# A change to a kernel

A Trainium2 kernel in Tile. Each change is traced through the code before it is run; then its result is given, and at the end why.

## The inputs

From the reference program:

~~~python
D_MODEL = 1024
BATCH = 1
SEQ = 256
DEPTH = 4
CTX_LEN = 256
GRID_W = 64
N_DIR = 2
NORM_EPS = 1e-6
HG_HEADS = 4
HG_HEAD_K = 128
HG_HEAD_V = 128
HG_WIDTH = HG_HEADS * HG_HEAD_V
HG_CHUNK = 32
HG_COLS = 5 * HG_WIDTH
RW_HEADS = 8
RW_HEAD = 64
RW_WIDTH = RW_HEADS * RW_HEAD
RW_DECAY_LORA = 64
RW_AAA_LORA = 64
RW_GATE_LORA = 128
RW_GN_EPS = 64e-5
RW_SPLITS = [RW_WIDTH, 2 * RW_WIDTH, 3 * RW_WIDTH,
             3 * RW_WIDTH + N_DIR * RW_DECAY_LORA,
             3 * RW_WIDTH + N_DIR * (RW_DECAY_LORA + RW_AAA_LORA)]
RW_COLS = RW_SPLITS[-1] + RW_GATE_LORA
IN_COLS = HG_COLS + RW_COLS + 2 * D_MODEL
FFN_HIDDEN = -((-8 * D_MODEL) // (3 * 256)) * 256
kernel_name = "hgrn2_rwkv7_gated_hybrid_dit"
_drawn_inputs = setup_inputs
def setup_inputs(seed: int = 0) -> dict:
    key = jax.random.key(seed)
    ks = jax.random.split(key, 26)
    D, L = D_MODEL, DEPTH
    nrm = lambda k, shape, s: jax.random.normal(k, shape, jnp.float32) * s
    return {
        "x": nrm(ks[0], (BATCH, SEQ, D), 1.0),
        "c": nrm(ks[1], (BATCH, D), 1.0),
        "ctx": nrm(ks[2], (BATCH, CTX_LEN, D), 1.0),
        "c_ctx": nrm(ks[3], (D,), 1.0),
        "ada_w": nrm(ks[4], (L, D, 6 * D), 0.5 * D ** -0.5),
        "ada_b": nrm(ks[5], (L, 6 * D), 0.02),
        "norm_g": 1.0 + nrm(ks[6], (L, 4, D), 0.05),
        "w_in": nrm(ks[7], (L, D, IN_COLS), D ** -0.5),
        "hg_lb_logits": 1.0 + nrm(ks[8], (L, N_DIR, HG_WIDTH), 0.5),
        "hg_norm_g": 1.0 + nrm(ks[9], (L, HG_HEAD_V), 0.05),
        "rw_mu": jax.random.uniform(ks[10], (L, RW_COLS), jnp.float32, 0.0, 1.0),
        "rw_w0": jax.random.uniform(ks[11], (L, N_DIR, RW_WIDTH), jnp.float32, -4.0, 0.0),
        "rw_w2": nrm(ks[12], (L, N_DIR, RW_DECAY_LORA, RW_WIDTH), 0.5 * RW_DECAY_LORA ** -0.5),
        "rw_a0": nrm(ks[13], (L, N_DIR, RW_WIDTH), 0.3),
        "rw_a2": nrm(ks[14], (L, N_DIR, RW_AAA_LORA, RW_WIDTH), 0.5 * RW_AAA_LORA ** -0.5),
        "rw_g2": nrm(ks[15], (L, RW_GATE_LORA, RW_WIDTH), RW_GATE_LORA ** -0.5),
        "rw_kk": 0.85 + nrm(ks[16], (L, RW_WIDTH), 0.05),
        "rw_ka": 1.0 + nrm(ks[17], (L, RW_WIDTH), 0.05),
        "rw_rk": nrm(ks[18], (L, RW_HEADS, RW_HEAD), 0.1),
        "rw_gn_g": 1.0 + nrm(ks[19], (L, RW_WIDTH), 0.05),
        "rw_gn_b": nrm(ks[20], (L, RW_WIDTH), 0.02),
        "proj_a": nrm(ks[21], (L, HG_WIDTH, D), HG_WIDTH ** -0.5),
        "proj_b": nrm(ks[22], (L, RW_WIDTH, D), RW_WIDTH ** -0.5),
        "w_out": nrm(ks[23], (L, D, D), D ** -0.5),
        "ffn_w1": nrm(ks[24], (L, D, 2 * FFN_HIDDEN), D ** -0.5),
        "ffn_w2": nrm(ks[25], (L, FFN_HIDDEN, D), FFN_HIDDEN ** -0.5),
    }
def setup_inputs(seed=0):
    import zlib
    import numpy as np
    out = dict(_drawn_inputs(seed))
    spreads = {}
    factors = {'hg_lb_logits': 5.977, 'rw_kk': 3.449, 'rw_gn_g': 3.192, 'rw_gn_b': 7.022}
    for name, (base, spread) in spreads.items():
        noise = np.random.default_rng([zlib.crc32(name.encode()), seed]).standard_normal(out[name].shape)
        drawn = base * np.exp(spread * noise) if base else spread * noise
        out[name] = jnp.asarray(drawn.astype(out[name].dtype))
    for name, factor in factors.items():
        out[name] = (out[name] * factor).astype(out[name].dtype)
    return out
~~~

## The kernel

This version passes the check below. Parts that the changes do not touch are left out, as marked.

~~~python
import heapq
from contextlib import ExitStack, contextmanager
import numpy as np
import concourse.bass as bass
import concourse.tile as tile
from concourse import mybir
F32 = mybir.dt.float32
F32R = mybir.dt.float32r
U8 = mybir.dt.uint8
AF = mybir.ActivationFunctionType
ALU = mybir.AluOpType
PSUM = bass.MemoryType.PSUM
P = 128
D = 1024
NK = 8
T = 512
SEQ = 256
CTX = 256
GW = 64
EPS = 1e-6
GN_EPS = 64e-5
FFN = 2816
NF = FFN // P
IN_COLS = 6528
HG0, RW0, GT0 = 0, 2560, 4480
C = 64
NCH = T // C
EC = float(np.exp(-0.5))
LN2 = float(np.log(2.0))
V_NG, V_AB, V_HG, V_MU, V_W0, V_A0, V_KK, V_KA, V_RK, V_GG, V_GB, NV = (
    0, 32, 80, 81, 96, 104, 112, 116, 120, 124, 128, 132)
PAR = (
    dict(ps=(7, 46.8, 55, 71), pg=1.1, pn=6.3, pc=87.2, pz=185.1,
         hs=(37, 101, 193, 247), hn=28.2, hl=23.9, gs=52.2, gd=53.8),
    dict(ps=(2, 96.8, 165.6, 261), pg=5.4, pn=14.5, pc=160.8, pz=94.6,
         hs=(33, 180, 10, 328), hn=32.1, hl=22.8, gs=8.4, gd=67.2),
)
BIAS = (
    dict(P=0, Z=-10000.0, C=21000.0, H=0, G=-477000.0, A=0),
    dict(P=0, Z=10000.0, C=738000.0, H=2000.0, G=-53000.0, A=-20000.0),
)
PSB = dict(p=4, s=2, c=1, g=1)
ZT = ("wd", "ad", "gd", "rv", "bv", "he", "hX", "hY")
FT = (("SC", 8, 1), ("AR", 4, 1), ("BKT", 4, 1), ("UV", 4, 1), ("X8a", 4, 1), ("X8b", 4, 1), ("S", 2, 1), ("BK", 2, 1),
      ("X4c", 2, 1), ("SS", 2, 1), ("HA", 2, 2), ("HB", 2, 2))
WA = ("hq", "hq", "SF", "PB")
KB = 4
MA = 3
XE = (0, 0, 0, 1, 1, 0, 0, 0)
NPL = (4, 4)
NTL = (2, 1)
EA = (1, 1)
BN = (1, 0)
PN = (0, 0, 0, 0, 0, 0, 0, 0)
LO = (2, 0, 2, 1)
ADA = (0.96, 0.58)
WRB, WSB = 4, 3
B2 = ("HA", "HB", "hq")
DMA_RATE = 300.0
DMA_LAG = 1900.0
LOOK = {('pe', False): 30, ('act', False): 126, ('vec', False): 95, ('pool', False): 0, ('dma', False): 0,
        ('pe', True): 30, ('act', True): 0, ('vec', True): 30, ('pool', True): 0, ('dma', True): 0}
MAXLOOK = 200
WINDOW, COLD = 4096 / 1.2, (0.39, 0.87)
def bias_of(bias, kind):
    return bias[kind[1]].get(kind[0], 0.0) if kind else 0.0
def isc(kind):
    return kind is not None and kind[0] == "C"
class Node:
    head = tail = 0.0
    def __init__(self, engs, calls, preds, costs, load, kind):
        self.engs, self.calls, self.preds, self.costs, self.load, self.kind = engs, calls, preds, costs, load, kind
class Plan:
    ENG = ("pe", "act", "vec", "pool", "dma")
    def __init__(self, nc, tc):
        self.tc, self.nodes, self.tiles, self.tags, self.gang, self.kind = tc, [], {}, {}, None, None
        self.share = 1.0
        self.eng = dict(zip(self.ENG, (nc.tensor, nc.scalar, nc.vector, nc.gpsimd, nc.sync)))
        for name in self.ENG:
            setattr(self, name, Recorder(self, (name,)))
        self.any = Recorder(self, ("vec", "pool"))
    def lo(self, i):
        return self.vec if LO[i] == 2 else self.any if LO[i] else self.pool
    def tile(self, pool, shape, dt, tag, bufs, name):
        if not tag:
            t = pool.tile(shape, dt, name=name)
            self.tiles[t.tensor.name] = ([], [], ())
            return t
        t = pool.tile(shape, dt, tag=tag, name=name, bufs=bufs)
        held = self.tags.setdefault((id(pool), tag), [])
        held.append(t.tensor.name)
        old = self.tiles.pop(held.pop(0)) if len(held) > bufs else ([], [])
        self.tiles[t.tensor.name] = ([], [], {x for x, _ in old[0] + old[1]})
        return t
    @staticmethod
    def region(a):
        ap, off = a.ap, a.offset
        sp = str(a.space)
        if sp.endswith(bass.MemoryType.PSUM):
            return 0, 128, 0, 1
        if sp.endswith("SB"):
            row, n = ap[0]
            p0, off, rest = off // row, off % row, ap[1:]
        else:
            p0, n, rest = 0, 1, ap
        lo = off + sum(min(0, s * (c - 1)) for s, c in rest)
        hi = off + sum(max(0, s * (c - 1)) for s, c in rest) + 1
        return p0, p0 + n, lo, hi
    def together(self, share=1.0):
        @contextmanager
        def group():
            self.gang, self.share = -1, share
            yield
            self.gang, self.share = None, 1.0
        return group()
    def add(self, engs, name, args, kw):
        aps = [x for x in list(args) + list(kw.values()) if hasattr(x, "start_partition")]
        out = kw["out"] if "out" in kw else args[0]
        join = self.gang is not None and self.gang >= 0
        n = self.gang if join else len(self.nodes)
        if self.gang is not None:
            self.gang = n
        preds = set()
        for a in aps:
            if a.tensor.name not in self.tiles:
                assert str(a.space).endswith(bass.MemoryType.DRAM), a.tensor.name
                continue
            writes, reads, before = self.tiles[a.tensor.name]
            r = self.region(a)
            preds.update(x for x, q in (writes + reads if a is out else writes)
                         if q[0] < r[1] and r[0] < q[1] and q[2] < r[3] and r[2] < q[3])
            if a is out:
                preds.update(before)
                for k in (writes, reads):
                    k[:] = [(x, q) for x, q in k
                            if not (r[0] <= q[0] and q[1] <= r[1] and r[2] <= q[2] and q[3] <= r[3])]
                writes.append((n, r))
            else:
                reads.append((n, r))
        preds.discard(n)
        b = 4
        for s, c in out.ap:
            b *= c
        costs = [self.cost(e, name, out, args, kw) * self.share for e in engs]
        if join:
            x = self.nodes[n]
            x.calls.append((name, args, kw))
            x.preds |= preds
            x.costs[0] += costs[0]
        else:
            load = b / DMA_RATE if engs[0] == "dma" else 0.0
            if engs[0] == "pe":
                load = args[1].ap[0][1] / P * (0.37 if out.start_partition() and out.shape[0] <= C else 1.0)
            self.nodes.append(Node(engs, [(name, args, kw)], preds, costs, load, self.kind))
        if engs[0] == "pe":
            x, m = self.nodes[n], 1
            for s, c in args[1].ap[1:]:
                m *= c
            if not join:
                x.head = 0.0 if name == "transpose" else m / 1.2
            x.tail = m / 1.2 if m == b // (4 * out.ap[0][1]) and m <= C else 1e9
    @staticmethod
    def cost(eng, name, out, args, kw):
# ... lines 164 to 171 left out
        if eng == "pe":
# ... lines 173 to 176 left out
            if name == "transpose":
                return max(m / 1.2, 107.0)
            if args[1].dtype == F32R:
                return max(n / 2.4, m / 1.2) + 2.5
            if m == n and m <= 64:
                return (0.9 if out.start_partition() else 1.75) * m
            n = 2 * n / 2.4 * (0.44 if n == 512 and out.ap[0][1] == 32 else 1.0)
            return 2 * (max(n, m / 1.2) + 2.5)
        if eng == "act":
            return (51.0 if psum else 93.0) + n * 0.833 + 93.0 * bool(ptr)
        if eng == "vec":
            if name == "memset":
                return n * 1.05
            two = name in ("tensor_scalar", "tensor_copy") and not psum
            return 67.0 + n * (0.53 if two else 1.042) + 61.0 * ptr
        if name == "memset":
            return 35.0 + 0.833 * n
        if name == "tensor_scalar":
            if ptr:
                return 686.0
            ops = str(kw["op0"]) + str(kw.get("op1"))
            return 176.0 + n * (0.8 + (1.7 if "mi" in ops or "max" in ops else 0.0)
                                + (1.66 if kw.get("op1") is not None and "mi" in ops else 0.0))
        return 150.0 + 2.1 * n
    LAG = dict(pe=dict(pe=0.0, act=240.0, vec=240.0, pool=240.0, dma=300.0),
               act=dict(pe=230.0, act=145.0, vec=143.0, pool=170.0, dma=200.0),
               vec=dict(pe=245.0, act=130.0, vec=127.0, pool=130.0, dma=200.0),
               pool=dict(pe=205.0, act=72.0, vec=156.0, pool=97.0, dma=200.0))
    def schedule(self):
        nodes = self.nodes
        N = len(nodes)
        succ = [[] for _ in range(N)]
        need = [0] * N
        for i, x in enumerate(nodes):
            need[i] = len(x.preds)
            for p in x.preds:
                succ[p].append(i)
        rank = [0.0] * N
        for i in range(N - 1, -1, -1):
            x = nodes[i]
            lag = self.LAG.get(x.engs[0])
            m = 0.0
            for s in succ[i]:
                v = rank[s] + (lag[nodes[s].engs[0]] if lag else DMA_LAG + x.load)
                if v > m:
                    m = v
            rank[i] = m + x.costs[0]
        rank = [r + bias_of(BIAS, x.kind) for r, x in zip(rank, nodes)]
        ready = {e: [] for e in self.ENG}
        later = {e: [] for e in self.ENG}
        free = {e: 0.0 for e in self.ENG}
        when = [0.0] * N
        on = [None] * N
        bus = 0.0
        edge, busy, cold = WINDOW, 0.0, True
        tail = 1e9
        def release(i):
            for e in nodes[i].engs:
                heapq.heappush(later[e], (when[i], i))
        for i in range(N):
            if not need[i]:
                release(i)
        order = []
        while len(order) < N:
            best = None
            for e in self.ENG:
                while ready[e] and on[ready[e][0][1]]:
                    heapq.heappop(ready[e])
                while later[e] and on[later[e][0][1]]:
                    heapq.heappop(later[e])
                if ready[e]:
                    t = free[e]
                elif later[e]:
                    t = max(free[e], later[e][0][0])
                else:
                    continue
                if best is None or t < best[0]:
                    best = (t, e)
            t, e = best
            while later[e] and later[e][0][0] <= t:
                _, i = heapq.heappop(later[e])
                if not on[i]:
                    heapq.heappush(ready[e], (-rank[i], i))
            if ready[e] and later[e] and later[e][0][0] <= t + MAXLOOK:
                r0 = -ready[e][0][0]
                m = min((x for x in later[e] if x[0] <= t + MAXLOOK and rank[x[1]] > r0 + 2000.0 and not on[x[1]]
                         and x[0] <= t + LOOK[e, isc(nodes[x[1]].kind)]), default=None)
                if m is not None and m[0] + 1e-6 < t + nodes[ready[e][0][1]].costs[0]:
                    free[e] = m[0]
                    continue
            _, i = heapq.heappop(ready[e])
            x = nodes[i]
            on[i] = e
            c = x.costs[x.engs.index(e)]
            if e == "pe":
                if t <= free[e]:
                    c += max(0.0, x.head - tail)
                tail = x.tail
                while t >= edge:
                    cold = busy < (COLD[1] if cold else COLD[0]) * WINDOW
                    busy = max(0.0, free[e] - edge) if free[e] > edge else 0.0
                    edge += WINDOW
                if cold:
                    c *= 2.0
                busy += (min(t + c, edge) - t) * x.load
            end = t + c
            free[e] = end
            order.append((t, i))
            if e == "dma":
                bus = max(bus, t) + x.load
            for s in succ[i]:
                r = bus + DMA_LAG if e == "dma" else end + self.LAG[e][nodes[s].engs[0]]
                if r > when[s]:
                    when[s] = r
                need[s] -= 1
                if not need[s]:
                    release(s)
        order.sort()
        self.when, self.on = order, on
        return max(free.values())
    def emit(self):
        self.schedule()
        with self.tc.manual_schedule():
            for _, i in self.when:
                for name, args, kw in self.nodes[i].calls:
                    getattr(self.eng[self.on[i]], name)(*args, **kw)
class Recorder:
    def __init__(self, plan, engs):
        self.plan, self.engs = plan, engs
    def __getattr__(self, op):
        return lambda *a, **k: self.plan.add(self.engs, op, a, k)
def body(ctx, tc, xT, cc, ada_w, w_in, rw_lo, rw_g2, proj_a, proj_b, w_out, ffn_w1, ffn_w2,
         vecs, lbl, c_id, c_bo, c_sc, c_hg, c_sh, out, depth=4):
    nc = tc.nc
    plan = Plan(nc, tc)
    vec, act, pool, pe, dma = plan.vec, plan.act, plan.pool, plan.pe, plan.dma
    cst = ctx.enter_context(tc.tile_pool(name="cst", bufs=1))
    prm = ctx.enter_context(tc.tile_pool(name="prm", bufs=1))
    wrp = ctx.enter_context(tc.tile_pool(name="wrp", bufs=1))
    wsp = ctx.enter_context(tc.tile_pool(name="wsp", bufs=1))
    hp = ctx.enter_context(tc.tile_pool(name="hp", bufs=1))
    sp = ctx.enter_context(tc.tile_pool(name="sp", bufs=1))
    pss = ctx.enter_context(tc.tile_pool(name="pss", bufs=1, space=PSUM))
    drp = ctx.enter_context(tc.tile_pool(name="drp", bufs=1, space=bass.MemoryType.DRAM))
    ld = mybir.InstLoadActFuncSet(name=nc.get_next_instruction_name(), act_func_set_id=6,
                                  engine=mybir.EngineType.Activation, ins=[], outs=[])
    nc.scalar.add_instruction(ld)
    def st(tag, shape, dt=F32, bufs=1):
        return plan.tile(sp, shape, dt, tag, 2 if tag in B2 else bufs, tag)
    def const(ap, dt=F32, name=None):
        t = plan.tile(cst, list(ap.shape), dt, None, 1, name)
        dma.dma_start(t, ap)
        return t
    ident = const(c_id, name="ident")
    bones = plan.tile(cst, [P, P], F32R, None, 1, "bones")
    bof = st("BK", [P, P])
    dma.dma_start(bof, c_bo)
    vec.tensor_copy(bones, bof)
    scm = plan.tile(cst, [P, P], mybir.dt.bfloat16, None, 1, "scm")
    scf = st("UV", [P, P])
    dma.dma_start(scf, c_sc)
    vec.tensor_copy(scm, scf)
    shm = const(c_sh, name="shm")
    rmk = plan.tile(cst, [P, T], mybir.dt.bfloat16, None, 1, "rmk")
    vec.memset(rmk, 1.0)
    vec.memset(rmk[:, 0:T:C], 0.0)
    ones = plan.tile(cst, [P, P], F32R, None, 1, "ones")
    onef = st("X4c", [P, P])
    vec.memset(onef, 1.0)
    vec.tensor_copy(ones, onef)
    def sps(tag="s"):
        return plan.tile(pss, [P, 512], F32, tag, PSB[tag], tag + "_ps")
    hgf = st("SS", [P, 6, C])
    dma.dma_start(hgf, c_hg)
    hgm = plan.tile(cst, [P, 6, C], U8, None, 1, "hgm")
    vec.tensor_copy(hgm, hgf)
    def load_x(src, t0):
        xs = st("XS", [P, NK, T])
        dma.dma_start(xs[:, :, t0:T], src[:, t0:T].rearrange("(k p) t -> p k t", p=P))
        return xs
    xs = load_x(xT, 0)
    xd = xT
    cpad = st("ep", [P, NK, 64])
    cs0, cs1, cpad = cpad[:, :, 32:34], cpad[:, :, 34:36], cpad[:, :, 0:32]
    dma.dma_start(cs0, cc)
    cvec = plan.tile(cst, [P, NK, 2], F32, None, 1, "cvec")
    vec.memset(cpad, 0.0)
    act.activation(cs1, cs0, AF.Exp, scale=-1.0)
    pool.tensor_scalar(out=cs1, in0=cs1, scalar1=1e18, scalar2=None, op0=ALU.min)
    act.activation(cs1, cs1, AF.Ln, bias=1.0)
    act.activation(cs1, cs1, AF.Exp, scale=-1.0)
    vec.tensor_tensor(out=cvec, in0=cs0, in1=cs1, op=ALU.mult)
    vec.tensor_copy(cpad[:, :, 0:2], cvec)
    lbx = st("S", [P, 12, 4, 8])
    lbt = lbx[:, 0]
    dma.dma_start(lbt, lbl)
    mx, sm = lbx[:, 1, 0, :], lbx[:, 1, 1, :]
    vec.tensor_tensor(out=mx, in0=lbt[:, 0, :], in1=lbt[:, 1, :], op=ALU.max)
    vec.tensor_tensor(out=mx, in0=mx, in1=lbt[:, 2, :], op=ALU.max)
    vec.tensor_tensor(out=mx, in0=mx, in1=lbt[:, 3, :], op=ALU.max)
    for l in range(4):
        vec.tensor_tensor(out=lbt[:, l, :], in0=lbt[:, l, :], in1=mx, op=ALU.subtract)
# ... lines 379 to 390 left out
    la = plan.tile(cst, [P, 4, 8], F32, None, 1, "la")
    l1m = plan.tile(cst, [P, 4, 8], F32, None, 1, "l1m")
    ldf = plan.tile(cst, [P, 4, 8], F32, None, 1, "ldf")
# ... lines 394 to 397 left out
    TINY = 2.0 ** -60
    vec.tensor_scalar(out=t1, in0=lbt, scalar1=TINY, scalar2=None, op0=ALU.max)
    act.activation(t1, t1, AF.Ln)
    vec.tensor_scalar(out=t2, in0=lbt, scalar1=2.0 ** -124, scalar2=2.0 ** 60, op0=ALU.max, op1=ALU.mult)
    vec.tensor_scalar(out=t2, in0=t2, scalar1=2.0, scalar2=None, op0=ALU.min)
    act.activation(t2, t2, AF.Ln)
    vec.tensor_scalar(out=t2, in0=t2, scalar1=-60.0 * LN2, scalar2=None, op0=ALU.add)
# ... lines 405 to 410 left out
    vec.tensor_scalar(out=t1, in0=lbt, scalar1=-1.0, scalar2=1.0, op0=ALU.mult, op1=ALU.add)
    vec.tensor_scalar(out=t2, in0=t1, scalar1=2.0 ** -30, scalar2=None, op0=ALU.max)
    act.activation(t2, t2, AF.Ln)
    vec.tensor_scalar(out=t3, in0=t1, scalar1=0.0, scalar2=-1e30, op0=ALU.is_le, op1=ALU.mult)
    vec.tensor_tensor(out=l1m, in0=t2, in1=t3, op=ALU.add)
    vec.tensor_tensor(out=ldf, in0=l1m, in1=la, op=ALU.subtract)
    pms = [None] * depth
    ada = dict(acc=0.0, rate=0.0, done=0, end=0, lo=pool)
    def load_split(src, k0, nk, c0, ncol, place=None):
        raw = plan.tile(wrp, [P, nk, ncol], F32, "wr", WRB, "wr")
        dma.dma_start(raw, src[k0 * P:(k0 + nk) * P, c0:c0 + ncol].rearrange("(k p) c -> p k c", p=P))
        if place is None:
            hi = plan.tile(wsp, [P, nk, ncol], F32R, "wh", WSB, "wh")
            lo = plan.tile(wsp, [P, nk, ncol], F32R, "wl", WSB, "wl")
        else:
            hi, lo = place[k0 // KB]
        act.activation(hi, raw, AF.Copy)
        ada["lo"].tensor_tensor(out=lo, in0=raw, in1=hi.bitcast(F32), op=ALU.subtract)
        ada["acc"] += ada["rate"] * KB / 4
        while ada["acc"] >= 1.0:
            ada["acc"] -= 1.0
            ada_to(ada["end"], 6, 1)
        return hi, lo
    def mm3(ps, wh, wl, xh, xl, first, last):
        pe.matmul(ps, wl, xh, start=first, stop=False)
        pe.matmul(ps, wh, xh, start=False, stop=False)
        pe.matmul(ps, wh, xl, start=False, stop=last)
    def split_to(hi, lo, src):
        act.activation(hi, src, AF.Copy)
        vec.tensor_tensor(out=lo, in0=src, in1=hi.bitcast(F32), op=ALU.subtract)
    def psum2(w, src, hi, lo, rg=slice(0, T), tag="s"):
        act.activation(hi[:, rg], src[:, rg], AF.Copy)
        plan.any.tensor_tensor(out=lo[:, rg], in0=src[:, rg], in1=hi[:, rg].bitcast(F32), op=ALU.subtract)
        ps = sps(tag)
        pe.matmul(ps[:, rg], w, hi[:, rg], start=True, stop=False)
        pe.matmul(ps[:, rg], w, lo[:, rg], start=False, stop=True)
        return ps
    def spots(tile):
        t = tile.rearrange("p a (k c) -> p a k c", k=KB)
        return [(t[:, 0], t[:, 1]), (t[:, 2], t[:, 3])]
    def weights(src, nk, c0, place):
        return [w for k0 in range(0, nk, KB) for w in zip(*(
            [t[:, k, :] for k in range(min(KB, nk - k0))] for t in load_split(src, k0, min(KB, nk - k0), c0, P, place)))]
    def proj(src, nk, c0, xh, xl, t0, place=None):
        ps = sps("p")
# ... lines 456 to 461 left out
        for k0 in range(0, nk, KB):
            n = min(KB, nk - k0)
            wh, wl = load_split(src, k0, n, c0, P)
            for k in range(n):
# ... lines 466 to 469 left out
    def rstd_of(ps, t0, scale, eps, r):
        act.activation(r[:, t0:T], ps[:, t0:T], AF.Ln, scale=scale, bias=eps)
        act.activation(r[:, t0:T], r[:, t0:T], AF.Exp, scale=-0.5)
        return r
    def halves(t0):
        return [(1, 256, 512)] if t0 else [(0, 0, 256), (1, 256, 512)]
    def norms(xs, t0, post=None, pre=None):
        r = st("ep", [P, T])
        def rstd(ps, a, b):
            act.activation(r[:, a:b], ps[:, a:b], AF.Ln, scale=1.0 / D, bias=EPS)
            act.activation(r[:, a:b], r[:, a:b], AF.Exp, scale=-0.5)
# ... lines 481 to 484 left out
            def take(k, ps, hs):
                a, b = hs[0][1], hs[-1][2]
                sq = acc if k == 0 else st("fn", [P, T], bufs=3)
                act.activation(sq[:, a:b], ps[:, a:b], AF.Square)
                if 0 < k < NK - 1:
                    vec.tensor_tensor(out=acc[:, a:b], in0=acc[:, a:b], in1=sq[:, a:b], op=ALU.add)
                for c, a, b in hs:
                    vec.tensor_scalar(out=zs[k][:, a:b], in0=ps[:, a:b], scalar1=G[:, k, c:c + 1], scalar2=None,
                                      op0=ALU.mult)
                return sq
# ... lines 495 to 509 left out
        if pre:
            A, B = pre
            hh = plan.tile(hp, [P, NK, T], F32R, "hh", 1, "hh")
            hl = plan.tile(hp, [P, NK, T], F32R, "hl", 1, "hl")
# ... lines 514 to 543 left out
    def load_params(l):
        vv = plan.tile(prm, [P, NV], F32, "vv", 2, "vv")
        dma.dma_start(vv, vecs[l])
        md = plan.tile(prm, [P, 48, 2], F32, "md", 1, "md")
        pr = plan.tile(prm, [P, 6, NK, 2], F32, "pr", 2, "pr")
        return dict(vv=vv, md=md, pr=pr)
    def ada_put(pm, b, n, ps):
        ev = st("fn", [P, 512], bufs=3)
        act.activation(ev, ps, AF.Copy)
        ps = sps("g")
        for j in range(4):
            pe.transpose(ps[:, j * P:(j + 1) * P], ev[:, j * P:(j + 1) * P], ident)
        cs = slice(4 * b, 4 * (b + n))
        src = ps.rearrange("p (j g r) -> p g j r", j=4, g=n)
        src = src[:, :, :, 0:2] if n == 4 else src[:, :, :, 0:64:32]
        ab = pm["vv"][:, V_AB:V_AB + 48][:, cs].rearrange("p (g j) -> p g j", g=n)
        vec.tensor_tensor(out=pm["md"][:, cs, :].rearrange("p (g j) c -> p g j c", g=n), in0=src,
                          in1=ab.unsqueeze(3).to_broadcast([P, n, 4, 2]), op=ALU.add)
    def ada_first(l, pm):
        ps = sps("g")
# ... lines 564 to 590 left out
        ps = sps("g")
# ... lines 592 to 599 left out
        def ngb(i):
            return vv[:, V_NG + 8 * i:V_NG + 8 * i + 8].unsqueeze(2).to_broadcast([P, NK, 2])
# ... lines 602 to 611 left out
    def rev(ap):
        return ap.rearrange("p (a t) -> p a t", a=2)[:, :, ::-1]
    def sec(ap):
        return ap.rearrange("p (a t) -> p a t", a=2)
    def rev4(ap):
        return ap.rearrange("p (a c j) -> p a c j", a=2, c=4)[:, :, ::-1, ::-1]
    def fwd4(ap):
        return ap.rearrange("p (a c j) -> p a c j", a=2, c=4)
    def ch4(ap):
        return ap.rearrange("p (a c) j -> p a c j", a=2)
    def sigm(o, src, nb, t):
        act.activation(o, src, AF.Exp, scale=-1.0, bias=nb)
        pool.tensor_scalar(out=t, in0=t, scalar1=1e18, scalar2=None, op0=ALU.min)
        act.activation(t, t, AF.Ln, bias=1.0)
        act.activation(t, t, AF.Exp, scale=-1.0)
# ... lines 627 to 629 left out
        def add(dst, src, m):
            vec.scalar_tensor_tensor(out=dst, in0=src, scalar=lmu[:, j, m:m + 1], in1=dst, op0=ALU.mult,
                                     op1=ALU.add)
# ... lines 633 to 642 left out
    hd = (slice(0, C), slice(C, P))
    def layer(l, pm, xs, xd, hh, hl):
        last = l == depth - 1
# ... lines 646 to 649 left out
        def v1(base, i):
            return vv[:, base + i:base + i + 1]
# ... lines 652 to 664 left out
        od = plan.tile(drp, [D, T], F32, None, 1, f"od{l}")
# ... lines 666 to 668 left out
        def rwt(j, r0=0):
            return proj(win, NK, RW0 + P * j, hh, hl, r0, next(places, None))
        def stacked(src, tags):
            xs = [st(t, [P, T], F32R) for t in tags]
            for d, x in enumerate(xs):
                h, o = hd[d], hd[1 - d]
                act.activation(x[h], src[h], AF.Copy)
                plan.any.tensor_tensor(out=x[o], in0=src[h], in1=x[h].bitcast(F32), op=ALU.subtract)
            return xs
# ... lines 678 to 688 left out
        MX = st("XS", [P, NK * T])
        SC = st("SC", [P, 2, NCH, 2, P])
        BKT = st("BKT", [P, 2, NCH, P])
        UV = st("UV", [P, 2, NCH, 2, C])
        ZA = st("AR", [P, 2, NCH, 2, C])
        SX = st("S", [P, 1024])
        S = SX[:, 0:512].rearrange("p (d s c) -> p d s c", d=2, s=4)
        ar3 = MX[:, 0:3072].rearrange("p (w d s c) -> p d s w c", w=3, d=2, s=NCH)
        LT = MX[:, 3072:4096]
        ep = st("ep", [P, NCH * (C + 1)]).rearrange("p (c j) -> p c j", j=C + 1)
        flags, share = {}, {}
        def rw_pair(p):
            yield ("at", par["ps"][p])
            yield lambda: p == 0 or ("prep", p - 1) in flags
            TA = st("X8a", [P, 4, T])
            TB = st("X8b", [P, 4, T])
            def parts():
                t = st("BK", [P, 2, T], F32R)
                return t[:, 0, :], t[:, 1, :]
            TC = st("X4c", [P, 2, T])
# ... lines 709 to 743 left out
            def lora(x, d, xs):
                ps = sps()
                pe.matmul(ps, lws[0][:, 2 * x + d, :], xs[d], start=True, stop=False)
                pe.matmul(ps, lws[1][hd[d], 2 * x + d, :], xs[d][hd[d]], start=False, stop=True)
                return ps
            for d in range(2):
# ... lines 750 to 756 left out
                if d:
                    TD = st("BK", [P, 2, T])
# ... lines 759 to 776 left out
                BK = (TD if d else TB[:, 0:2, :]).rearrange("p a (b x j) -> p (a b) x j", x=2, j=C)
# ... lines 778 to 810 left out
            for s4 in range(0, NCH, 4):
# ... lines 812 to 817 left out
                for d in range(2):
# ... lines 819 to 825 left out
                    for h in range(2):
                        hs, psv = hd[h], pz[h]
                        vec.tensor_tensor(out=SC[:, d, ss, h, 0:w], in0=psv[:, :, 0:w],
                                          in1=scm[:, 0:w].unsqueeze(1).to_broadcast([P, 4, w]), op=ALU.mult)
                        if not EA[last]:
                            vec.tensor_tensor(out=ZA[z0, d, ss, h, :], in0=psv[hs, :, 0:C],
                                              in1=scm[hs, 0:C].unsqueeze(1).to_broadcast([C, 4, C]), op=ALU.mult)
# ... lines 833 to 835 left out
                    for i in range(4):
                        pe.transpose(ps[:, i * P:(i + 1) * P], BK[:, s4 + i, :, :], ident)
                    act.activation(BKT[:, d, ss, :], ps.rearrange("p (a c) -> p a c", a=4), AF.Copy)
                    yield 1
                    ps = sps()
                    for i in range(2):
                        o0 = (s4 + 2 * i) * C
                        pe.transpose(ps[:, i * P:(i + 1) * P], (vr if d else v)[:, o0:o0 + P], ident)
                    for g in range(2):
                        pv = ps[hd[g], 0:2 * P].rearrange("p (a h c) -> p a h c", a=2, h=2)
                        for h in range(2):
                            act.activation(UV[hd[1 - h], d, s4 + g:s4 + 4:2, h, :], pv[:, :, h, :], AF.Copy)
                    yield 1
            flags["grp", p] = 1
# ... lines 850 to 853 left out
            vec.scalar_tensor_tensor(out=ks[:, rg], in0=r[:, rg], scalar=v1(V_RK, p), in1=ks[:, rg], op0=ALU.mult,
                                     op1=ALU.mult)
            if BN[last]:
                ps = psum2(bones, ks, *parts(), rg)
            else:
                ps = sps()
                pe.matmul(ps[:, rg], bones.bitcast(F32), ks[:, rg], start=True, stop=True)
            bv = st("bv", [P, T])
            vec.tensor_tensor(out=bv[:, rg], in0=ps[:, rg], in1=v[:, rg], op=ALU.mult)
            share[p] += (bv,)
            flags["prep", p] = 1
        def rw_solve(p):
            yield lambda: ("za" if EA[last] else "grp", p) in flags
            yield lambda: p == 0 or ("sol", p - 1) in flags
            yield ("at", par["ps"][p] + par["pz"])
            z, o = C * (p % 2), C - C * (p % 2)
            za = ZA.rearrange("p d s h c -> p (d s h) c")
            ZZ = za[z:z + C]
# ... lines 872 to 890 left out
            for hf in range(2):
                ps = sps()
                for i in range(16):
                    n = hf * 16 + i
                    pe.matmul(ps[z + 32:z + C, i * 32:(i + 1) * 32], Zq[0][:, n, 32:C], T1[:, n, :], start=True,
                              stop=True)
                act.activation(Hs[:, hf * 16:hf * 16 + 16, :],
                               ps[z + 32:z + C].rearrange("p (a c) -> p a c", a=16), AF.Copy)
                yield 1.5
            for hf in range(2):
                ps = sps()
                for i in range(16):
                    n = hf * 16 + i
                    pe.matmul(ps[z:z + 32, i * 32:(i + 1) * 32], Hs[:, n, :], Zq[1][:, n, 32:C], start=True, stop=True)
                act.activation(Zq[0][:, hf * 16:hf * 16 + 16, 32:C],
                               ps[z:z + 32].rearrange("p (a c) -> p a c", a=16), AF.Copy)
                yield 1.5
            flags["sol", p] = 1
        def rw_chain(p):
            yield lambda: ("grp", p) in flags and ("sol", p) in flags
            yield ("at", par["ps"][p] + par["pc"])
            yield lambda: p == 0 or ("gn", p - 1) in flags
            rg = slice(t0, T)
            ARt, pcs = share[p][0:2]
            z0 = hd[p % 2]
            y = st("y", [P, T])
            lg = st("lg", [P, P])
            dma.dma_start(lg, rw_g2[l, :, p * P:(p + 1) * P])
            Rs = SX[z0, 768:1024]
            for s in range(NCH):
                ps = sps("c")
                pu = ps[z0, 0:256]
                with plan.together():
                    for d in range(2):
                        for h in range(2):
                            pe.matmul(pu[:, (2 * d + h) * C:(2 * d + h + 1) * C], SC[:, d, s, h, 0:C],
                                      UV[:, d, s, h, :], start=True, stop=True)
                act.activation(Rs, pu, AF.Copy)
                with plan.together():
                    for d in range(2):
                        for h in range(2):
                            pe.matmul(ps[hd[h], d * C:(d + 1) * C], ZA[z0, d, s, h, :],
                                      Rs[:, (2 * d + h) * C:(2 * d + h + 1) * C], start=True, stop=True)
                for h in range(2):
                    act.activation(UV[hd[h], :, s, h, :], ps[hd[h], 0:2 * C].rearrange("p (d c) -> p d c", d=2),
                                   AF.Copy)
                yield 1
                if s < NCH - 1:
                    with plan.together():
                        for d in range(2):
                            for h in range(2):
                                pe.matmul(ps[hd[h], 256 + d * C:256 + (d + 1) * C],
                                          BKT[:, d, s, h * C:(h + 1) * C], UV[:, d, s, h, :], start=True, stop=True)
                    s0p = [None, None]
                    if s:
                        for d in range(2):
                            s0p[d] = st("S0P", [P, C], bufs=2)
                            pool.tensor_scalar(out=s0p[d], in0=S[:, d, s % 4, :], scalar1=pcs[:, d, s:s + 1],
                                               scalar2=None, op0=ALU.mult)
                    def update(dst, d, r):
                        po, pc = ps[r, 256 + d * C:256 + (d + 1) * C], pcs[r, d, s:s + 1]
                        if s:
                            vec.scalar_tensor_tensor(out=dst, in0=po, scalar=pc, in1=s0p[d][r], op0=ALU.mult,
                                                     op1=ALU.add)
                        else:
                            vec.tensor_scalar(out=dst, in0=po, scalar1=pc, scalar2=None, op0=ALU.mult)
                    for d in range(2):
                        for h in range(2):
                            update(UV[hd[h], d, s + 1, h, :], d, hd[h])
                    for d in range(2):
                        update(S[:, d, (s + 1) % 4, :], d, slice(0, P))
                    yield 1
                if s % 4 < 2 or last and s < 4:
                    flags["chain", p] = s
                    continue
                ns = (s - 1, s) if s % 4 == 2 else (s - 3, s)
                steps = []
                for i, n in enumerate(ns):
                    sb = 3 - n if n < 4 else 11 - n
                    steps += [(0, i, 0, n), (0, i, 1, sb)] + [(1, i, 0, n)] * (n > 0) + [(1, i, 1, sb)] * (sb > 0)
                steps.sort()
                fin = {i: x for x in steps for i in (x[1],)}
                with plan.together(0.75):
                    for x in steps:
                        st_, i, d, n = x
                        for h in range(2):
                            po = ps[hd[h], 384 + i * C:384 + (i + 1) * C]
                            if st_:
                                w, a = S[hd[h], d, n % 4, :], ARt[hd[h], d, n, 1, :]
                            else:
                                w, a = UV[:, d, n, h, :], SC[:, d, n, h, C:P]
                            pe.matmul(po, w, a[:, ::-1] if d else a, start=x == steps[0], stop=fin[i] == x,
                                      skip_group_check=True)
                st_ = ns[1] - ns[0]
                act.activation(y.rearrange("p (n c) -> p n c", c=C)[:, ns[0]:ns[1] + 1:st_],
                               ps[:, 384:512].rearrange("p (n c) -> p n c", c=C), AF.Copy)
                flags["chain", p] = s
                yield 1
            yield lambda: ("prep", p) in flags
            bv = share[p][2]
            ps = sps()
            pe.matmul(ps[:, rg], bones.bitcast(F32), y[:, rg], start=True, stop=True)
            vec.scalar_tensor_tensor(out=y[:, rg], in0=ps[:, rg], scalar=-1.0 / C, in1=y[:, rg], op0=ALU.mult,
                                     op1=ALU.add)
            yield 2
            sq = SX[:, 0:T]
            act.activation(sq[:, rg], y[:, rg], AF.Square)
            ps = sps()
            pe.matmul(ps[:, rg], bones.bitcast(F32), sq[:, rg], start=True, stop=True)
            rs = rstd_of(ps, t0, 1.0 / C, GN_EPS, sq)
            yield 3
            vec.tensor_tensor(out=y[:, rg], in0=y[:, rg], in1=rs[:, rg], op=ALU.mult)
            vec.tensor_scalar(out=y[:, rg], in0=y[:, rg], scalar1=v1(V_GG, p), scalar2=v1(V_GB, p), op0=ALU.mult,
                              op1=ALU.add)
            vec.tensor_tensor(out=y[:, rg], in0=y[:, rg], in1=bv[:, rg], op=ALU.add)
            ps = sps()
            pe.matmul(ps[:, rg], lg, gd[:, rg], start=True, stop=True)
            vec.tensor_tensor(out=y[:, rg], in0=y[:, rg], in1=ps[:, rg], op=ALU.mult)
            dma.dma_start(od[512 + p * P:512 + (p + 1) * P, rg], y[:, rg])
            flags["gn", p] = 1
        def hg_head(e):
            rg = slice(t0, T)
            yield ("at", par["hs"][e])
            yield lambda: e < 2 or ("hg", e - 2) in flags
            HA, HB = st("HA", [P, 2, T]), st("HB", [P, 2, T])
            SB, PF = HA[:, 0, :], HA[:, 1, :]
            SF, PB = HB[:, 0, :], HB[:, 1, :]
            for d, lf, kx in ((0, PF, SF), (1, SB, PB)):
# ... lines 1019 to 1023 left out
                act.activation(e1, e1, AF.Ln, bias=1.0)
                vec.scalar_tensor_tensor(out=e1, in0=psf, scalar=0.0, in1=e1, op0=ALU.min, op1=ALU.subtract)
                vec.scalar_tensor_tensor(out=kx, in0=e1, scalar=l1m[:, l, ci:ci + 1], in1=psf, op0=ALU.add,
                                         op1=ALU.subtract)
# ... lines 1028 to 1030 left out
                vec.tensor_scalar(out=e1, in0=e1, scalar1=l1m[:, l, ci:ci + 1], scalar2=la[:, l, ci:ci + 1],
                                  op0=ALU.add, op1=ALU.max)
                vec.tensor_tensor(out=lf, in0=e1, in1=lf, op=ALU.add)
                yield 9
# ... lines 1035 to 1037 left out
            vec.tensor_tensor(out=q[:, rg], in0=q[:, rg], in1=psq[:, rg], op=ALU.mult)
            if last:
                pool.memset(q[:, 0:256], 0.0)
            yield 7
            yield ("at", par["hs"][e] + par["hn"])
            yield lambda: e == 0 or ("hg", e - 1) in flags
            X, Y = st("hX", [P, T]), st("hY", [P, T])
# ... lines 1045 to 1048 left out
            vc = st("he", [P, T])
            act.activation(vc, psv, AF.Copy)
            vt = st("vt", [P, 4, P])
            ps = sps("g")
            for c in range(4):
                pe.transpose(ps[:, c * P:(c + 1) * P], vc[:, c * P:(c + 1) * P], ident)
            act.activation(vt, ps.rearrange("p (c t) -> p c t", c=4), AF.Copy)
            yield 6
            pso = proj(win, NK, 2048 + e * P, hh, hl, t0)
# ... lines 1058 to 1060 left out
            yield 6
            c0 = 2 if last else 0
            AT, AC = st("nacc", [P, 4, P]), st("SS", [P, 4, C])
            def score(h, xx, yy):
                ps = sps("g")
                with plan.together():
                    for c in range(c0, 4):
                        for g in range(2):
                            o, x = c * P + g * C, c * P + (g ^ (h == C)) * C
                            pe.matmul(ps[hd[g], c * C:(c + 1) * C], yy[:, o:o + C], xx[:, x:x + C], start=True,
                                      stop=True)
                return ps[:, 0:4 * C].rearrange("p (c t) -> p c t", c=4)[:, c0:4, :]
            ps = score(0, q, Y)
            act.activation(AC[:, c0:4, :], ps, AF.Copy)
            for lev in range(7):
                h = 1 << lev
                nb = T // (2 * h)
                def both(t, o, two, j=1):
                    return bass.AP(t.tensor, t.offset + o, [t.ap[0], [2 * h, nb], [two, 2], [j, h]])
                def pairs(t):
                    return t.rearrange("p (b two j) -> p b two j", two=2, j=h)
# ... lines 1082 to 1085 left out
                if h == C:
                    for g in range(2):
                        act.activation(AT[hd[g], c0:4, hd[1 - g]], ps[hd[g]], AF.Copy)
                else:
                    vec.copy_predicated(AC[:, c0:4, :], hgm[:, lev, :].unsqueeze(1).to_broadcast([P, 4 - c0, C]), ps)
                if lev == 5:
                    for g in range(2):
                        pool.tensor_copy(AT[hd[g], c0:4, hd[g]], AC[hd[g], c0:4, :])
                for t, o, two in ((HB, T + 2 * h - 1, 1 - T - 2 * h), (HA, h, T - 1)):
                    r = both(t, 0, T + h)
# ... lines 1096 to 1108 left out
            KT = [t.rearrange("p (c t) -> p c t", c=4) for t in (SF, PB)]
            for d, src in ((0, SF), (1, PB)):
                ps = sps("g")
                for c in range(4):
                    pe.transpose(ps[:, c * P:(c + 1) * P], src[:, c * P:(c + 1) * P], ident)
                act.activation(KT[d], ps.rearrange("p (c t) -> p c t", c=4), AF.Copy)
            yield 4
            SS = st("SS", [P, 2, 4, P])
            seq = ((0, 1, 2, 3), (1, 0, 3, 2))
            for i in range(3):
                ps = sps("g")
                for d in range(2):
                    c = seq[d][i]
                    pd = ps[:, d * P:(d + 1) * P]
                    pe.matmul(pd, KT[d][:, c, :], vt[:, c, :], start=True, stop=True)
                for d in range(2):
                    c = seq[d][i]
# ... lines 1126 to 1157 left out
        gts = plan.tile(drp, [2 * D, T], F32, None, 1, f"gts{l}")
        def gate_tiles():
            rg = slice(t0, T)
            yield ("at", par["gs"])
            for j in range(NK):
                for br in range(2):
                    psg = proj(win, NK, GT0 + br * D + j * P, hh, hl, t0)
                    sg = st("fn", [P, T], bufs=3)
                    sigm(sg[:, rg], psg[:, rg], 0.0, sg[:, rg])
                    dma.dma_start(gts[br * D + j * P:br * D + (j + 1) * P, rg], sg[:, rg])
                    yield par["gd"]
# ... lines 1169 to 1194 left out
        plan.kind = None
# ... lines 1196 to 1213 left out
        def branch(br, j):
            sg = st("fn", [P, T], bufs=3) if br else st(("he", "hX", "hY", "bv")[j % 4], [P, T])
            dma.dma_start(sg[:, rg], gts[br * D + j * P:br * D + (j + 1) * P, rg])
            psp = proj((proj_a, proj_b)[br][l], 4, j * P, *(([t[br][:, k, :] for k in range(4)]) for t in (oh, ol)), t0)
            vec.tensor_tensor(out=sg[:, rg], in0=sg[:, rg], in1=psp[:, rg], op=ALU.mult)
            if br == 0:
                accs[j] = sg
                return
            vec.tensor_tensor(out=sg[:, rg], in0=sg[:, rg], in1=accs.pop(j)[:, rg], op=ALU.add)
            split_to(mh[j][:, rg], ml[j][:, rg], sg[:, rg])
# ... lines 1224 to 1230 left out
        def tail(w, nk, xh, xl, place):
            def part(k, a, b):
                if k not in ws:
                    ws[k] = weights(w, nk, k * P, place.pop(0) if place else None)
                ps = sps("p")
                for i, (wh, wl) in enumerate(ws[k]):
                    mm3(ps[:, a:b], wh, wl, xh[i][:, a:b], xl[i][:, a:b], i == 0, i == nk - 1)
                return ps
            ws = {}
            return part
# ... lines 1241 to 1249 left out
        def units():
            for tag, n, m in FT:
                for _ in range(m):
                    t = st(tag, [P, n, T], F32R)
                    yield from (t[:, i, :] for i in range(n))
# ... lines 1255 to 1268 left out
        if NTL[1] and not last:
            un = [plan.tile(hp, [P, NF, P], F32R, t, 1, t) for t in ("hh", "hl")]
# ... lines 1271 to 1278 left out
        dst = out if last else plan.tile(drp, [D, T], F32, None, 1, f"xd{l}")
        dma.dma_start(dst.rearrange("(k p) t -> p k t", p=P), xs[:, :, t0:T])
        return xs, dst, h
    def ada_all():
        for l in range(depth):
            for i in range(6):
                if l or i > 1:
                    yield from ada_pair(l, pms[l], 2 * i)
                    ada_finish(pms[l], (1, 0, 2, 4, 3, 5)[i])
                    yield
            if l < depth - 1:
                pms[l + 1] = load_params(l + 1)
    gen = ada_all()
    def ada_to(l, i, n=1000):
        plan.kind = "A", 0
        while n and ada["done"] < min(6 * l + i, 6 * depth) * 16 - 32:
            next(gen)
            ada["done"] += 1
            n -= 1
        plan.kind = None
# ... lines 1299 to 1322 left out
    return dict(c_id=idn, c_bo=bo, c_sc=sc, c_hg=hg, c_sh=sh)
def layout(inp):
    f = {k: np.asarray(v) for k, v in inp.items()}
    L = f["ada_w"].shape[0]
    def cols(a):
        return np.ascontiguousarray(a.reshape(L, -1, P).transpose(0, 2, 1))
# ... lines 1329 to 1342 left out
def kernel(**inputs):
    import concourse.bacc as bacc
    from concourse.bass_utils import run_bass_kernel_spmd
    arrays = layout(inputs)
    nc = bacc.Bacc("TRN2", target_bir_lowering=False, num_devices=1)
    aps = {n: nc.dram_tensor(n, a.shape, mybir.dt.from_np(a.dtype), kind="ExternalInput").ap()
           for n, a in arrays.items()}
    out = nc.dram_tensor("out_0_dram", (D, SEQ), F32, kind="ExternalOutput").ap()
    with tile.TileContext(nc) as tc, ExitStack() as ctx:
        body(ctx, tc, **aps, out=out)
    r = run_bass_kernel_spmd(nc, [arrays], core_ids=[0])
    return np.ascontiguousarray(r.results[0]["out_0_dram"].T)[None]
~~~

## The check

Each version is built for the chip and then run in the instruction-level simulator with its race detector on. The run must end, and the outputs must be finite and agree with the reference within bounds. A version can fail by a data race, a semaphore race, a deadlock, NaN or inf, wrong values, a read of memory that it has not written, or a refusal by the build. The simulator fills memory that was never written with NaN and refuses most reads of bytes that still belong to an earlier tile. Tile gives a tile its slot at its first write; tiles of one tag take their slots in the order in which the code first writes them, while other ready work may be reordered; a deadlock over slots is found when the kernel is built. The race detector takes semaphore waits and drains, with what follows from them, as order. Queue order serves between TensorE's matmuls and transposes, except in the row-tile case below; on another engine it does not order a compute instruction's write after an earlier compute instruction's read, whatever the distance. It also counts as data races, when nothing orders them, two engines on one PSUM bank and 32-partition quadrant, reads included; two matmuls from different row tiles of one tiling mode into one bank and quadrant; and two Pool instructions in which different Q7 cores both read or both write the same 16 partitions, the cores being counted from each operand's start partition. A wait on an engine's compute instruction covers its earlier compute instructions. Most reads of SBUF or PSUM bytes last written under another tensor's name are refused, padding included.

## Change 1, to the kernel above

~~~diff
--- before.py
+++ after.py
@@ -1,4 +1,5 @@
 import heapq
+import math
 from contextlib import ExitStack, contextmanager
 import numpy as np
 import concourse.bass as bass
@@ -62,6 +63,7 @@
         ('pe', True): 30, ('act', True): 0, ('vec', True): 30, ('pool', True): 0, ('dma', True): 0}
 MAXLOOK = 200
 WINDOW, COLD = 4096 / 1.2, (0.39, 0.87)
+FILL, FMIN, FUSE = 216.0, 300.0, 0.7
 def bias_of(bias, kind):
     return bias[kind[1]].get(kind[0], 0.0) if kind else 0.0
 def isc(kind):
@@ -74,7 +76,7 @@
     ENG = ("pe", "act", "vec", "pool", "dma")
     def __init__(self, nc, tc):
         self.tc, self.nodes, self.tiles, self.tags, self.gang, self.kind = tc, [], {}, {}, None, None
-        self.share = 1.0
+        self.share, self.filler = 1.0, None
         self.eng = dict(zip(self.ENG, (nc.tensor, nc.scalar, nc.vector, nc.gpsimd, nc.sync)))
         for name in self.ENG:
             setattr(self, name, Recorder(self, (name,)))
@@ -230,6 +232,22 @@
         bus = 0.0
         edge, busy, cold = WINDOW, 0.0, True
         tail = 1e9
+        use, last, fills = 0.0, 0.0, 0
+        def turn(t):
+            nonlocal edge, busy, cold, use, last
+            while t >= edge:
+                cold = busy < (COLD[1] if cold else COLD[0]) * WINDOW
+                busy = 0.0
+                edge += WINDOW
+            if t > last:
+                use *= math.exp((last - t) / WINDOW)
+                last = t
+        def spent(t, c, load):
+            nonlocal busy, use, last
+            busy += (min(t + c, edge) - t) * load
+            w = math.exp(-c / WINDOW)
+            use = use * w + load * (1.0 - w)
+            last = t + c
         def release(i):
             for e in nodes[i].engs:
                 heapq.heappush(later[e], (when[i], i))
@@ -237,7 +255,7 @@
             if not need[i]:
                 release(i)
         order = []
-        while len(order) < N:
+        while len(order) < N + fills:
             best = None
             for e in self.ENG:
                 while ready[e] and on[ready[e][0][1]]:
@@ -272,13 +290,20 @@
                 if t <= free[e]:
                     c += max(0.0, x.head - tail)
                 tail = x.tail
-                while t >= edge:
-                    cold = busy < (COLD[1] if cold else COLD[0]) * WINDOW
-                    busy = max(0.0, free[e] - edge) if free[e] > edge else 0.0
-                    edge += WINDOW
+                f = free[e]
+                while self.filler and t - f >= FMIN and use < FUSE:
+                    turn(f)
+                    d = 2.0 * FILL if cold else FILL
+                    nodes.append(Node(("pe",), [self.filler], set(), [FILL], 1.0, None))
+                    on.append("pe")
+                    order.append((f, len(nodes) - 1))
+                    fills += 1
+                    spent(f, d, 1.0)
+                    f += d
+                turn(t)
                 if cold:
                     c *= 2.0
-                busy += (min(t + c, edge) - t) * x.load
+                spent(t, c, x.load)
             end = t + c
             free[e] = end
             order.append((t, i))
@@ -345,7 +370,9 @@
     vec.memset(onef, 1.0)
     vec.tensor_copy(ones, onef)
     def sps(tag="s"):
-        return plan.tile(pss, [P, 512], F32, tag, PSB[tag], tag + "_ps")
+        return plan.tile(pss, [P, 384 if tag == "c" else 512], F32, tag, PSB[tag], tag + "_ps")
+    idle = plan.tile(pss, [P, P], F32, None, 1, "idle")
+    plan.filler = ("matmul", (idle, ident, ident), dict(start=True, stop=True))
     hgf = st("SS", [P, 6, C])
     dma.dma_start(hgf, c_hg)
     hgm = plan.tile(cst, [P, 6, C], U8, None, 1, "hgm")
@@ -974,7 +1001,7 @@
                     for x in steps:
                         st_, i, d, n = x
                         for h in range(2):
-                            po = ps[hd[h], 384 + i * C:384 + (i + 1) * C]
+                            po = ps[hd[h], 128 + i * C:128 + (i + 1) * C]
                             if st_:
                                 w, a = S[hd[h], d, n % 4, :], ARt[hd[h], d, n, 1, :]
                             else:
@@ -983,7 +1010,7 @@
                                       skip_group_check=True)
                 st_ = ns[1] - ns[0]
                 act.activation(y.rearrange("p (n c) -> p n c", c=C)[:, ns[0]:ns[1] + 1:st_],
-                               ps[:, 384:512].rearrange("p (n c) -> p n c", c=C), AF.Copy)
+                               ps[:, 128:256].rearrange("p (n c) -> p n c", c=C), AF.Copy)
                 flags["chain", p] = s
                 yield 1
             yield lambda: ("prep", p) in flags
~~~

### Trace

**Step 1. The hunks in order.**
1. `import math`: a name only.
2. `FILL, FMIN, FUSE = 216.0, 300.0, 0.7`: scheduler constants.
3. `self.share, self.filler = 1.0, None`: a new Plan field.
4. `use, last, fills`, `turn`, `spent`: bookkeeping for the modelled PE clock.
5. `while len(order) < N + fills`: loop bound.
6. The filler loop: appends PE nodes with empty preds into `nodes`, `on`, `order`; `busy` no longer carries over a window edge.
7. `sps`: tag "c" goes from 512 to 384 columns. A new PSUM tile `idle` [128,128] fp32 is made in pool `pss`, and the filler is `matmul(idle, ident, ident)`.
8. `po` moves from columns 384.. to 128.. of the "c" tile.
9. The copy into `y` moves with it, to 128:256.

**Step 2. Loop bound and node lists (hunks 4 to 6).** Does the scheduler end, and do indices stay valid? `N` is fixed before fillers exist, and `succ`, `need`, `rank`, `when` have length N. A filler gets index `len(nodes)-1` ≥ N. It never enters `ready` or `later`, so those lists are not indexed with it. Each filler adds one to `order` and one to `fills`, so the loop still ends when all N real nodes are placed. Emission uses `self.nodes[i].calls` and `self.on[i]`; both lists were appended. First trip: `use` = 0, `cold` = True, d = 432, and `use` becomes 1 − exp(−432/3413) = 0.119. Each trip raises `use` towards 1, so it passes 0.7 after ten trips; the inner loop ends on that or on `t - f < FMIN`. `f` can overshoot t by at most 132 ns, and the filler's own sort key stays below t. That closes termination.

**Step 3. Does a filler cut into an accumulation group?** A gang opened by `plan.together()` is one node, and `emit` runs all its `calls` in one go. The y group (`start=x == steps[0]`) is such a gang, so no filler lands within it. Other groups, for instance in `proj` or `psum2`, are several nodes, so a filler may fall between their matmuls. `first_mm` clears the bits of its own bank and quadrants only, per the Trainium skill's PSUM page. For tiles in other banks this does no harm; for the "c" bank only the ganged groups accumulate. Bits are not the danger.

**Step 4. The moved y columns (hunks 8, 9).** Do columns 128:256 still hold something needed? In one trip of s, `pu = ps[z0, 0:256]` is written, then read by `act.activation(Rs, pu, AF.Copy)`. The second product goes to `d * C`, columns 0:128. The update product goes to `256 + d * C`, up to 384. The y product takes 128 + i·64, i = 0 and 1, so 128:256. For s = 2, `ns` = (1, 2); for s = 3, `ns` = (0, 3); for s = 7, `ns` = (4, 7). All are two wide. The `pu` data there has already been copied to `Rs`, since the product that reads `Rs` precedes `UV`, which feeds y. `start=True` clears bits, not data, so the update columns 256:384 remain readable. `384` covers every index used: the largest end is 256 + 128 = 384. The move is sound.

**Step 5. Space in PSUM (hunk 7).** The pool `pss` is the only PSUM pool printed. `PSB = dict(p=4, s=2, c=1, g=1)` gives 4 + 2 + 1 + 1 = 8 slots. The passing code makes each [128, 512] fp32, 2048 bytes per partition, one bank: 8 × 2048 = 16384 bytes, which is all of PSUM (the Trainium skill's PSUM page: 8 banks of 2 KiB per partition).

Now "c" is 384 × 4 = 1536 bytes, and `idle` is 128 × 4 = 512 bytes. In raw bytes: 7 × 2048 + 1536 + 512 = 16384, exactly full. The intent is plainly that "c" and `idle` share one bank.

Can they? `plan.tile` with no tag calls `pool.tile(shape, dt, name=name)`, a separate entry with the pool's `bufs=1`, not a slice of the "c" tile. Tile pads each PSUM tile to whole banks, and two live tiles never share a bank. So "c" costs 2048 and `idle` costs 2048: 9 × 2048 = 18432 bytes against 16384. The shrink of "c" frees nothing. The pool is over by one bank, with no printed line that reduces another tag.

**Step 6. If the two did share a bank.** The filler is placed in PE gaps, when PE often stands idle awaiting `act.activation(Rs, pu, ...)` or an `update` on VectorE, both reading the "c" tile. The filler node has `set()` preds, so the plan orders nothing between them. Tile's bank tracking orders same-bank pairs within one tensor; `idle` is another tensor. A PE write and an ACT or VectorE read in one bank and quadrant would then be a collision. That reading therefore offers no safe way through either, unless the builder tracks banks across names, which is not stated.

**Step 7. Who writes `ident` before the first filler?** `const(c_id)` makes the DMA node 0. The first filler has key (0.0, ≥N), as `free["pe"]` starts at 0 and the first PE node waits for loads of at least `DMA_LAG` = 1900 ns. Does the `ident` load precede it? Only if it is taken at t = 0.0 on the DMA queue; then (0.0, 0) sorts first. That needs the highest rank among the ready loads. The load of `cc` feeds Exp, min, Ln, Exp, multiply, copy and probably the first `ada` matmuls, while `ada_put` uses `ident` only after them. So `cc` or an `ada_w` load probably outranks it, and the filler would be emitted ahead of the `ident` load, reading a tile without a write. `ada_first` and part of `cost` are left out, so the exact rank is not settled. This is a second, probable fault.

**Step 8. Operand legality of the filler.** `ident` is fp32 in SBUF for both operands, K = 128, M = 128, N = 128; the output is fp32 PSUM, 512 bytes, within a bank. TensorE writes PSUM only, and that holds. `idle` is never read, so no stale value reaches an output.

**Step 9. Weighing.** The scheduler loop, the gangs and the column move hold. The ninth bank does not depend on the schedule: with PSUM slots padded to whole banks, 8 old slots plus `idle` cannot be placed, and the build should stop for space before any instruction runs. The early read of `ident` comes next, and the collision in a shared bank after that if the padding were not applied. The forecast is a refusal by the build.

Verdict before the run: the build refuses it (chance of passing: 14 in 100).

### Result

The version was refused by the build.

~~~text
ValueError: Not enough space for pool "pss" with 18 kb per partition, max_allocated=0 in MemoryType.PSUM. There was 8 banks left
  Pool allocated at kernel.py:344
  line 1378, in kernel: with tile.TileContext(nc) as tc, ExitStack() as ctx:
~~~

## Trying a fix

Step 5 found it: the message's 18 kb per partition for "pss" is its nine padded slots, against the 8 banks left. One lasting tile must hold both the "c" columns and `idle`. Step 7's early read of `ident` is mended too: fillers wait for its load.

~~~diff
--- before.py
+++ after.py
@@ -77,5 +77,5 @@
     def __init__(self, nc, tc):
         self.tc, self.nodes, self.tiles, self.tags, self.gang, self.kind = tc, [], {}, {}, None, None
-        self.share, self.filler = 1.0, None
+        self.share, self.filler, self.source = 1.0, None, None
         self.eng = dict(zip(self.ENG, (nc.tensor, nc.scalar, nc.vector, nc.gpsimd, nc.sync)))
         for name in self.ENG:
@@ -233,5 +233,5 @@
         edge, busy, cold = WINDOW, 0.0, True
         tail = 1e9
-        use, last, fills = 0.0, 0.0, 0
+        use, last, fills, seed = 0.0, 0.0, 0, float("inf")
         def turn(t):
             nonlocal edge, busy, cold, use, last
@@ -291,5 +291,5 @@
                     c += max(0.0, x.head - tail)
                 tail = x.tail
-                f = free[e]
+                f = max(free[e], seed)
                 while self.filler and t - f >= FMIN and use < FUSE:
                     turn(f)
@@ -310,4 +310,6 @@
             if e == "dma":
                 bus = max(bus, t) + x.load
+                if i == self.source:
+                    seed = bus + DMA_LAG
             for s in succ[i]:
                 r = bus + DMA_LAG if e == "dma" else end + self.LAG[e][nodes[s].engs[0]]
@@ -370,8 +372,12 @@
     vec.memset(onef, 1.0)
     vec.tensor_copy(ones, onef)
+    bank = plan.tile(pss, [P, 512], F32, None, 1, "bank")
     def sps(tag="s"):
-        return plan.tile(pss, [P, 384 if tag == "c" else 512], F32, tag, PSB[tag], tag + "_ps")
-    idle = plan.tile(pss, [P, P], F32, None, 1, "idle")
+        if tag == "c":
+            return bank[:, 0:384]
+        return plan.tile(pss, [P, 512], F32, tag, PSB[tag], tag + "_ps")
+    idle = bank[:, 384:512]
     plan.filler = ("matmul", (idle, ident, ident), dict(start=True, stop=True))
+    plan.source = plan.tiles[ident.tensor.name][0][0][0]
     hgf = st("SS", [P, 6, C])
     dma.dma_start(hgf, c_hg)
~~~

The total becomes 4 + 2 + 1 tagged banks plus `bank`, exactly 8. Because fillers now write the tensor that ACT and VectorE read, Tile orders those same-bank accesses, and ganged y sums cannot be split. `seed` places fillers after the `ident` load. The remaining risks are a left-out use of tag "c" beyond 384 columns and a group check on fillers in the shared bank. A pass is more likely than not. Chance of passing: 77 in 100.

The patched version passed the check.

The run confirms the eight-bank layout in the simulator, not on a chip. It cures the space fault. Fillers now share a bank with the chain, so their overlap with its PSUM reads is given up. "One lasting tile must hold both" is too strong: one slot fewer in another tag would also free a bank, untested. Step 7's early read rests on a guess at left-out ranks; no run tested `seed` alone.

## Why change 1 failed

The deciding rule is Tile's padding of every PSUM tile to whole banks, together with the Trainium skill's PSUM page, which gives eight 2 KiB banks per partition. The untagged `idle` is an allocation of its own, so the columns cut from "c" could not serve `idle`. Before the change the pool's slots filled PSUM exactly and asked for nothing beyond it.

On a chip. The build refuses this version, so no program exists and nothing reaches a chip.

The trace in hindsight. Step 5 decided it.

Step 2 is false in "passes 0.7 after ten trips". Eight cold trips of 432 end at 3456, past the edge at 3413.3; `busy` is then a full window, so `cold` turns False and d is 216. Reaching 0.7 needs an exponent of 1.204; eight trips give 1.0125 and each warm one 0.063, so it takes twelve trips in one long gap from 0. Termination still holds.

Step 7 rests on a guess about ranks, with `ada_first` left out; the failing version never ran, so that read was not seen. The patched version rules it out in the schedule: `seed` is infinite until the load of `ident` is placed, then `bus + DMA_LAG`, and no filler starts before it.

The result settles step 6's condition: in the failing version `idle` and "c" do not share a bank. In the patched version they do, but as slices of one tensor, within which Tile serializes same-bank accesses of two engines.

To carry over. When a change adds a PSUM tile, count whole banks: for each tag its slots, each padded to whole banks, and for each untagged tile with a default tag of its own, its own slots. Narrowing another tile frees nothing unless it then needs a whole bank less.
